# A change to a kernel

A Trainium2 kernel in raw Bass. Each change is traced through the code before it is run; then its result is given, and at the end why.

## The inputs

From the reference program:

~~~python
D_MODEL = 1024
BATCH = 1
SEQ = 1024
DEPTH = 1
DEC_BATCH = 8
DEC_SEQ = 16
PAST_LEN = 256
CHUNK = 64
EPS = 1e-6
NEG_INF = -1e30
N_HEADS_A = 8
N_KV_A = 2
GROUP_A = N_HEADS_A // N_KV_A
HEAD_DIM_A = 64
WINDOW = 128
WIN_CHUNKS = WINDOW // CHUNK
BAND = (WIN_CHUNKS + 1) * CHUNK
N_HEADS_B = 4
DK_B = 128
DV_B = 256
Q_A = N_HEADS_A * HEAD_DIM_A
KV_A = N_KV_A * HEAD_DIM_A
Q_B = N_HEADS_B * DK_B
V_B = N_HEADS_B * DV_B
D_IN = Q_A + 2 * KV_A + 2 * Q_B + 2 * V_B + 2 * D_MODEL
SPLITS = (Q_A,
          Q_A + KV_A,
          Q_A + 2 * KV_A,
          Q_A + 2 * KV_A + Q_B,
          Q_A + 2 * KV_A + 2 * Q_B,
          Q_A + 2 * KV_A + 2 * Q_B + V_B,
          Q_A + 2 * KV_A + 2 * Q_B + 2 * V_B)
N_KEYS = 128
N_EXPERTS = N_KEYS * N_KEYS
PEER_HEADS = 8
PEER_QDIM = 256
PEER_HALF = PEER_QDIM // 2
PEER_TOPK = 16
PEER_BLOCK = 128
kernel_name = 'streaming_swa_retention_peer_step'
_drawn_inputs = setup_inputs
def setup_inputs(seed: int = 0) -> dict:
    key = jax.random.key(seed)
    ks = jax.random.split(key, 20)
    f32 = jnp.float32
    def nrm(k, shape, scale):
        return jax.random.normal(k, shape, f32) * scale
    return {
        'x_prompt': nrm(ks[0], (BATCH, SEQ, D_MODEL), 1.0),
        'x_sample': nrm(ks[1], (DEC_BATCH, DEC_SEQ, D_MODEL), 1.0),
        'cache_swa_k': nrm(ks[2], (DEPTH, DEC_BATCH, WINDOW, N_KV_A, HEAD_DIM_A), 1.0),
        'cache_swa_v': nrm(ks[3], (DEPTH, DEC_BATCH, WINDOW, N_KV_A, HEAD_DIM_A), 1.0),
        'state_ret': nrm(ks[4], (DEPTH, DEC_BATCH, N_HEADS_B, DK_B, DV_B), 0.5),
        'norm_mix': 1.0 + nrm(ks[5], (DEPTH, D_MODEL), 0.01),
        'w_in': nrm(ks[6], (DEPTH, D_MODEL, D_IN), D_MODEL ** -0.5),
        'b_gate': nrm(ks[7], (DEPTH, 2 * D_MODEL), 0.02),
        'attn_sinks': nrm(ks[8], (DEPTH, N_HEADS_A), 0.5),
        'w_branch_a': nrm(ks[9], (DEPTH, Q_A, D_MODEL), Q_A ** -0.5),
        'w_branch_b': nrm(ks[10], (DEPTH, V_B, D_MODEL), V_B ** -0.5),
        'w_out': nrm(ks[11], (DEPTH, D_MODEL, D_MODEL), D_MODEL ** -0.5),
        'norm_ffn': 1.0 + nrm(ks[12], (DEPTH, D_MODEL), 0.01),
        'peer_w_q': nrm(ks[13], (DEPTH, D_MODEL, PEER_HEADS * PEER_QDIM), D_MODEL ** -0.5),
        'peer_sub_k1': nrm(ks[14], (DEPTH, N_KEYS, PEER_HALF), PEER_HALF ** -0.5),
        'peer_sub_k2': nrm(ks[15], (DEPTH, N_KEYS, PEER_HALF), PEER_HALF ** -0.5),
        'peer_u': nrm(ks[16], (DEPTH, N_EXPERTS, D_MODEL), D_MODEL ** -0.5),
        'peer_v': nrm(ks[17], (DEPTH, N_EXPERTS, D_MODEL), PEER_HEADS ** -0.5),
        'norm_final': 1.0 + nrm(ks[18], (D_MODEL,), 0.01),
    }
def setup_inputs(seed=0):
    import zlib
    import numpy as np
    out = dict(_drawn_inputs(seed))
    spreads = {}
    factors = {'norm_mix': 3.317,
     'b_gate': 5.9,
     'attn_sinks': 33.064,
     'norm_ffn': 12.088,
     'norm_final': 33.398}
    for name, (base, spread) in spreads.items():
        noise = np.random.default_rng([zlib.crc32(name.encode()), seed]).standard_normal(out[name].shape)
        drawn = base * np.exp(spread * noise) if base else spread * noise
        out[name] = jnp.asarray(drawn.astype(out[name].dtype))
    for name, factor in factors.items():
        out[name] = (out[name] * factor).astype(out[name].dtype)
    return out
~~~

## The kernel

This version passes the check below. Parts that the changes do not touch are left out, as marked.

~~~python
import math
from contextlib import ExitStack
import concourse.bass as bass
import numpy as np
from concourse import mybir
P = 128
D = 1024
KT = D // P
SEQ, DEC_B, DEC_S = 1024, 8, 16
NB = 1 + SEQ // P
CHUNK, WINDOW, EPS, NEG = 64, 128, 1e-6, -1e30
HA, KV, GRP, HD = 8, 2, 4, 64
# ... lines 13 to 16 left out
NKEY, PH, TOPK = 128, 8, 16
NEXP = NKEY * NKEY
NK = PH * TOPK
RING = 16
LOW = -3.0e38
LOG_DECAY = [math.log1p(-(2.0 ** (-5.0 - h))) for h in range(HB)]
f32 = mybir.dt.float32
u32 = mybir.dt.uint32
ALU = mybir.AluOpType
ACT = mybir.ActivationFunctionType
AX = mybir.AxisListType
def shape_tables():
# ... lines 29 to 34 left out
    row = np.arange(P)
# ... lines 36 to 47 left out
    t = {
        "ident": np.eye(P), "alibi": alibi, "alibi_s": alibi_s, "intra": intra, "intra_s": intra_s,
        "into": np.broadcast_to(into[None], (P, HB, P)), "into_s": np.broadcast_to(into_s[None], (P, HB, P)),
        "out_dec": out, "out_dec_s": out_s, "iota16": np.broadcast_to(np.arange(TOPK)[None, :], (P, TOPK)),
    }
    return {n: np.ascontiguousarray(a.reshape(P, -1).astype(np.float32)) for n, a in t.items()}
class Steps:
    def __init__(self, eng, sem, base=0):
        self.eng, self.sem, self.base, self.n = eng, sem, base, 0
    def did(self, ins):
        ins.then_inc(self.sem, 1)
        self.n += 1
    def settle(self):
# ... lines 61 to 66 stand in the diff
    with ctx:
        def sb(stack, name, shape, dt=f32):
            return stack.enter_context(nc.sbuf_tensor(name, shape, dt))
        def sem(name):
            return ctx.enter_context(nc.semaphore(name))
        def dram(name, shape, dt=f32):
            return nc.dram_tensor(name, shape, dt, kind="Internal").ap()
        z_d = dram("z_d", (NB * P, D_IN))
        x1_d = dram("x1_d", (NB * P, D))
        h2_d = dram("h2_d", (NB * P, D))
        idx_d = dram("idx_d", (NB * P, NK), u32)
        gate_d = dram("gate_d", (NB * P, NK))
        ps = ctx.enter_context(nc.psum_tensor("ps", [P, 8, 512], f32))
        ident = sb(ctx, "ident", [P, P])
        s_const = sem("s_const")
        def bank(b, n=1):
            return ps[:, b:b + n, :].rearrange("p b n -> p (b n)")
        def rows(ap, blk):
            return ap[bass.ds(blk * P, P), :] if not isinstance(blk, int) else ap[blk * P:(blk + 1) * P, :]
        s_xt, s_x, s_g = sem("s_xt"), sem("s_x"), sem("s_g")
        s_w = [sem(f"s_w{i}") for i in range(2)]
        s_ssq, s_ms, s_sq, s_rstd, s_xg = sem("s_ssq"), sem("s_ms"), sem("s_sq"), sem("s_rstd"), sem("s_xg")
        s_mm = sem("s_mm")
        s_zact, s_zdve = sem("s_zact"), sem("s_zdve")
        s_zst = [sem(f"s_zst{i}") for i in range(2)]
        s_zfree = [sem(f"s_zfree{i}") for i in range(2)]
        s_pool, s_sp = sem("s_pool"), sem("s_sp")
        AB = 6
        with ExitStack() as a:
# ... lines 96 to 100 left out
            ssq = sb(a, "ssq", [P, NB])
# ... lines 102 to 105 left out
            with nc.Block() as block:
                @block.sync
                def _(sp):
                    sp.dma_start(gm[:], t["norm_mix"]).then_inc(s_g, 16)
                    for k in range(KT):
                        sp.dma_start(xg[:, k, :], t["x_t"][k * P:(k + 1) * P, :]).then_inc(s_xt, 16)
                    sp.dma_start(xn[:], t["x"].rearrange("(b p) d -> p b d", p=P)).then_inc(s_x, 16)
                    sp.dma_start(ident[:], t["ident"]).then_inc(s_const, 16)
                    sp.sem_inc(s_zfree[0], 1)
                    sp.sem_inc(s_zfree[1], 1)
                    with sp.Fori(0, WT // 2) as i:
                        for p in range(2):
                            sp.wait_ge(s_zact, NB * i + (5 if p == 0 else 9) + AB // 2)
                            sp.sem_inc(s_sp, 1)
                            sp.wait_ge(s_zdve, NB * i + (4 if p == 0 else 9) + AB // 2)
                            sp.sem_inc(s_sp, 1)
                            sp.dma_start(z_t[:, :, bass.ds((2 * i + p) * WC, WC)], zo[:, p]).then_inc(s_zst[p], 16)
                            sp.wait_ge(s_zst[p], 16 * i + 16)
                            sp.sem_inc(s_zfree[p], 1)
                @block.gpsimd
                def _(g):
                    for p in range(2):
                        g.dma_start(w[:, p].rearrange("p k c -> p (k c)"), t["w_in"][p * P:(p + 1) * P, :]).then_inc(s_w[p], 16)
                    with g.Fori(1, WT // 2) as i:
                        for p in range(2):
                            g.wait_ge(s_mm, NB * (2 * i + p - 1))
                            g.sem_inc(s_pool, 1)
                            g.dma_start(w[:, p].rearrange("p k c -> p (k c)"),
                                        t["w_in"][bass.ds((2 * i + p) * P, P), :]).then_inc(s_w[p], 16)
                @block.scalar
                def _(act):
                    act.wait_ge(s_x, 16)
                    for b in range(NB):
                        if b >= 2:
                            act.wait_ge(s_ssq, b - 1)
                        S.activation(junk[:, b % 2, :], xn[:, b, :], ACT.Square, accum_out=ssq[:, b:b + 1]).then_inc(s_ssq, 1)
                    act.wait_ge(s_ms, 1)
                    S.activation(rstd[:], ssq[:], ACT.Sqrt).then_inc(s_sq, 1)
                    act.wait_ge(s_rstd, 1)
                    act.sem_inc(s_zact, AB // 2)
                    with act.Fori(0, WT // 2) as i:
                        for n in range(0, 2 * NB, 2):
                            if n in (0, 10):
                                act.wait_ge(s_zfree[n // NB], i + 1)
                            act.wait_ge(s_mm, 2 * NB * i + n + 1)
                            S.activation(zo[:, n // NB, n % NB, :], ps[:, n % AB, 0:WC], ACT.Copy,
                                         scale=rstd[:, n % NB:n % NB + 1]).then_inc(s_zact, 1)
                @block.vector
                def _(v):
                    v.wait_ge(s_g, 16)
                    for k in range(KT):
                        v.wait_ge(s_xt, 16 * KT)
# ... lines 158 to 172 left out
                def _(pe):
                    pe.wait_ge(s_xg, KT)
                    with pe.Fori(0, WT // 2) as i:
                        for n in range(2 * NB):
                            p, b = n // NB, n % NB
                            if b == 0:
                                pe.wait_ge(s_w[p], 16 * i + 16)
                            pe.wait_ge(s_zdve if n % 2 else s_zact, NB * i + n // 2 + 1)
                            for k in range(KT):
                                mm = T.matmul(ps[:, n % AB, 0:WC], xg[:, k, b * P:(b + 1) * P], w[:, p, k, :],
                                              start=(k == 0), stop=(k == KT - 1))
                            mm.then_inc(s_mm, 1)
# ... lines 185 to 191 left out
        s_vstep, s_qbd, s_tab = sem("b_dve_step"), sem("b_qbd"), sem("b_prompt_tables")
        with ExitStack() as b_:
            Z = sb(b_, "Z", [P, D_IN])
            X = sb(b_, "X", [P, D])
# ... lines 196 to 237 left out
            c_ = ExitStack()
# ... lines 239 to 354 left out
                V.tensor_tensor(X[:], X[:], bank(6, 2), ALU.add).then_inc(s["x1"], 1)
# ... lines 356 to 361 left out
            with nc.Block() as block:
                @block.sync
                def _(sp):
# ... lines 365 to 413 left out
                def _(pe):
# ... lines 415 to 492 left out
                def _(act):
# ... lines 494 to 496 left out
                    S.activation(kbT[:].rearrange("p h n -> p (h n)"), bank(2), ACT.Copy).then_inc(s["qkv"], 1)
                    act_exps(act, 0, WINDOW + DEC_S)
                    act.wait_ge(s["pt"], 1)
                    S.activation(PT[:, :, 0, :], bank(0, 2).rearrange("p (b n) -> p b n", b=DEC_B), ACT.Copy).then_inc(s["ptc"], 1)
                    act_tail(act, 0)
                    with act.Fori(1, NB) as blk:
                        act.wait_ge(s["t1"], blk + 1)
                        S.activation(qaT[:].rearrange("p h n -> p (h n)"), bank(0), ACT.Copy)
                        S.activation(kbT[:].rearrange("p h n -> p (h n)"), bank(2), ACT.Copy).then_inc(s["qkv"], 1)
                        act_exps(act, blk, 2 * P)
                        act.wait_ge(s["pt"], blk + 1)
                        S.activation(PT[:, 0:4].rearrange("p h c n -> p (h c n)"), bank(0, 2), ACT.Copy).then_inc(s["ptc"], 1)
                        act_tail(act, blk)
                @block.vector
                def _(v):
# ... lines 512 to 520 left out
                    V.tensor_copy(qbT[:].rearrange("p h n -> p (h n)"), bank(1)).then_inc(s_qbd, 1)
# ... lines 522 to 524 left out
                    V.tensor_tensor(diag, bank(1).rearrange("p (h b n) -> p h b n", h=HB, b=DEC_B),
                                    into_s[:].rearrange("p h (b n) -> p h b n", b=DEC_B), ALU.mult).then_inc(s_qm, 1)
# ... lines 527 to 540 left out
                    V.tensor_copy(PT[0:DEC_S, :, 1, :], ps[0:DEC_S, 2:4, :].rearrange("p c (b n) -> p (c b) n", n=P)).then_inc(s["ptc"], 1)
                    v.wait_ge(s["oat"], 1)
                    V.tensor_copy(oaT[:].rearrange("p j n -> p (j n)"), bank(4)).then_inc(s["oatc"], 1)
                    v.wait_ge(s["st"], 1)
                    V.tensor_tensor(atm[:].rearrange("p h n -> p (h n)"), bank(5), intra_s[:].rearrange("p h n -> p (h n)"), ALU.mult).then_inc(s["atm"], 1)
                    v.wait_ge(s["ro"], 1)
                    for h in range(HB):
                        v.wait_ge(s_smm, h + 1)
                        V.scalar_tensor_tensor(st_s[:, h].rearrange("p b n -> p (b n)"), st_s[:, h].rearrange("p b n -> p (b n)"),
                                               math.exp(DEC_S * LOG_DECAY[h]), bank(0, 4), ALU.mult, ALU.add).then_inc(s_supd, 1)
# ... lines 551 to 556 left out
                    with v.Fori(1, NB) as blk:
                        step = Steps(v, s_vstep, 1 + (blk - 1) * DVE_B)
# ... lines 559 to 566 left out
                        V.tensor_copy(qbT[:].rearrange("p h n -> p (h n)"), bank(1))
                        V.tensor_copy(kaT[:, 1], ps[:, 3, 0:P]).then_inc(s["qkv"], 1)
                        v.wait_ge(s["scores"], blk + 1)
                        sc = ps[:, 4:8, :].rearrange("p b (h n) -> p (b h) n", h=2)
                        V.scalar_tensor_tensor(Pr[:, :, P:], sc[:, :, P:], HD ** -0.5, alibi[:, :, P:], ALU.mult, ALU.add)
                        V.scalar_tensor_tensor(Pr[:, :, 0:P], sc[:, :, 0:P], HD ** -0.5, alibi_c[:], ALU.mult, ALU.add).then_inc(s["sm_s"], 1)
                        dve_softmax(v, blk, 2 * P, sink[:], step)
                        dve_probs(v, blk, 2 * P)
                        v.wait_ge(s["pt"], blk + 1)
                        V.tensor_copy(PT[:, 4:8].rearrange("p h c n -> p (h c n)"), bank(2, 2)).then_inc(s["ptc"], 1)
                        v.wait_ge(s["st"], blk + 1)
                        V.tensor_tensor(atm[:].rearrange("p h n -> p (h n)"), bank(5), intra[:].rearrange("p h n -> p (h n)"), ALU.mult).then_inc(s["atm"], 1)
                        v.wait_ge(s["oat"], blk + 1)
                        V.tensor_copy(oaT[:].rearrange("p j n -> p (j n)"), bank(4)).then_inc(s["oatc"], 1)
                        V.tensor_copy(kaT[:, 0], kaT[:, 1])
                        V.tensor_copy(va[:, 0], va[:, 1])
                        V.tensor_copy(alibi_c[:], alibi[:, :, 0:P]).then_inc(s["keep"], 1)
                        v.wait_ge(s["kvp"], blk)
                        for h in range(HB):
                            q = V.scalar_tensor_tensor(st[:, h, :], st[:, h, :], math.exp(P * LOG_DECAY[h]),
                                                       ps[:, 2 + h // 2, (h % 2) * DV:(h % 2 + 1) * DV], ALU.mult, ALU.add)
# ... lines 588 to 596 stand in the diff
            io = sb(c_, "io", [P, TOPK])
            H = sb(c_, "H", [P, D])
            hT = sb(c_, "hT", [P, KT, P])
            Q = sb(c_, "Q", [P, 16, P])
            qT = sb(c_, "qT", [P, 16, P])
            SC = sb(c_, "SC", [P, 16, NKEY])
            VV = sb(c_, "VV", [P, 16, TOPK])
            II = sb(c_, "II", [P, 16, TOPK], u32)
            IF = sb(c_, "IF", [P, 16, TOPK])
            CA = sb(c_, "CA", [P, PH, TOPK * TOPK])
            BV = sb(c_, "BV", [P, PH, TOPK])
            BP = sb(c_, "BP", [P, PH, TOPK], u32)
            AU = sb(c_, "AU", [P, 2, NK], u32)
            AF = sb(c_, "AF", [P, 2, NK])
            I12 = sb(c_, "I12", [P, 2, NK])
# ... lines 612 to 860 stand in the diff
    i = {n: np.asarray(a) for n, a in inputs.items()}
    x = np.concatenate([i["x_sample"].reshape(P, D), i["x_prompt"].reshape(SEQ, D)], 0)
    pair = [h for j in range(GRP) for h in (j, GRP + j)]
    w_in = i["w_in"][0]
    w_in = np.concatenate([w_in[:, :HA * HD].reshape(D, HA, HD)[:, pair].reshape(D, HA * HD), w_in[:, HA * HD:]], 1)
    sinks = i["attn_sinks"][0]
    a = {
        "x": x, "x_t": x.T,
        "w_in": w_in.reshape(KT, P, WT, WC).transpose(2, 1, 0, 3).reshape(WT * P, KT * WC),
        "norm_mix": i["norm_mix"][0].reshape(KT, P).T,
        "b_gate": i["b_gate"], "norm_ffn": i["norm_ffn"], "norm_final": i["norm_final"].reshape(1, D),
        "sinks": sinks.reshape(1, HA), "sinks_rows": np.repeat(sinks, DEC_S).reshape(P, 1),
        "cache_kt": i["cache_swa_k"].reshape(DEC_B * WINDOW, P).T,
# ... lines 874 to 877 left out
        "peer_w_q": i["peer_w_q"][0], "sub_k1t": i["peer_sub_k1"][0].T, "sub_k2t": i["peer_sub_k2"][0].T,
        "peer_u": i["peer_u"][0], "peer_v": i["peer_v"][0],
# ... lines 880 to 895 left out
~~~

## The check

Each version is built for the chip and then run in the instruction-level simulator with its race detector on. The run must end, and the outputs must be finite and agree with the reference within bounds. A version can fail by a data race, a semaphore race, a deadlock, NaN or inf, wrong values, a read of memory that it has not written, or a refusal by the build. The simulator fills memory that was never written with NaN and refuses most reads of bytes that still belong to an earlier tile. The race detector takes semaphore waits and drains, with what follows from them, as order. Queue order serves between TensorE's matmuls and transposes, except in the row-tile case below; on another engine it does not order a compute instruction's write after an earlier compute instruction's read, whatever the distance. It also counts as data races, when nothing orders them, two engines on one PSUM bank and 32-partition quadrant, reads included; two matmuls from different row tiles of one tiling mode into one bank and quadrant; and two Pool instructions in which different Q7 cores both read or both write the same 16 partitions, the cores being counted from each operand's start partition. A wait on an engine's compute instruction covers its earlier compute instructions. Most reads of SBUF or PSUM bytes last written under another tensor's name are refused, padding included.

## Change 1, to the kernel above

~~~diff
--- before.py
+++ after.py
@@ -61,6 +61,7 @@
         self.eng.wait_ge(self.sem, self.base + self.n)
 DVE_B = 2
 DVE_C = 15
+STEPS_C = 1 + (NB - 1) * DVE_B
 def trunk_kernel(nc, t, o):
     V, S, G, T = nc.vector, nc.scalar, nc.gpsimd, nc.tensor
     ctx = ExitStack()
@@ -588,9 +589,13 @@
                         q.then_inc(s["stn"], 1)
                         dve_tail(v, blk, step)
                         assert step.n == DVE_B, step.n
-        names = "hld ht htc q qc qt qtc sc scc v1 cand b2 ab abf i1 idxf idx gd ge gs gr gate gst".split()
-        c = {n: sem("c_" + n) for n in names}
-        s_cw, s_cgate = sem("c_weights"), sem("c_gate_steps")
+        c = {n: sem("c_" + n) for n in "hld ht hcp htc q qc qt qtc sc scc v1 cand b2 ab abf idxf idx gd ge gsum gr gate".split()}
+        d = {n: sem("d_" + n) for n in "x1 nf freed gelu act wgt accz y ssq ms sq r yo yst issued ixd pool gtc".split()}
+        s_cw, s_cgate = sem("c_weights"), sem("c_carry")
+        s_ring = [sem(f"d_ring{i}") for i in range(RING)]
+        UG = NK // PH
+        ORDER = [("u", 0)] + [x for g in range(1, PH) for x in (("u", g), ("v", g - 1))] + [("v", PH - 1)]
+        USES = 2 * NK // RING
         with ExitStack() as c_:
             wq = sb(c_, "wq", [P, KT, PH * 256])
             kt = sb(c_, "kt", [P, 2, NKEY])
@@ -612,249 +617,273 @@
             IX = sb(c_, "IX", [P, NK], u32)
             GT = sb(c_, "GT", [P, PH, TOPK])
             GS = sb(c_, "GS", [P, PH])
+            ring = sb(c_, "ring", [P, RING, D])
+            X1 = sb(c_, "X1", [P, D])
+            H2 = sb(c_, "H2", [P, D])
+            IXD = sb(c_, "IXD", [P, NK], u32)
+            GD = sb(c_, "GD", [P, NK])
+            DOT = sb(c_, "DOT", [P, NK])
+            GE = sb(c_, "GE", [P, NK])
+            WG = sb(c_, "WG", [P, NK])
+            ACC = sb(c_, "ACC", [P, 2, D])
+            nf = sb(c_, "nf", [P, D])
+            m4 = sb(c_, "m4", [P, 4])
+            def pe_keys(pe, blk):
+                pe.wait_ge(c["hld"], 16 * blk + 16)
+                pe.wait_ge(c["v1"], blk + 1)
+                for k in range(KT):
+                    mm = T.transpose(ps[:, k // 4, (k % 4) * P:(k % 4 + 1) * P], H[:, k * P:(k + 1) * P], ident[:])
+                mm.then_inc(c["ht"], 1)
+                pe.wait_ge(c["htc"], blk + 1)
+                for n in range(4):
+                    for k in range(KT):
+                        mm = T.matmul(bank(4 + n), hT[:, k, :], wq[:, k, n * 512:(n + 1) * 512], start=(k == 0), stop=(k == KT - 1))
+                    mm.then_inc(c["q"], 1)
+                pe.wait_ge(c["qc"], 2 * blk + 2)
+                for n in range(16):
+                    mm = T.transpose(ps[:, n // 4, (n % 4) * P:(n % 4 + 1) * P], Q[:, n, :], ident[:])
+                mm.then_inc(c["qt"], 1)
+                pe.wait_ge(c["qtc"], 2 * blk + 2)
+                for n in range(16):
+                    mm = T.matmul(ps[:, 4 + n // 4, (n % 4) * P:(n % 4 + 1) * P], qT[:, n, :], kt[:, n % 2, :], start=True, stop=True)
+                mm.then_inc(c["sc"], 1)
+            def act_keys_first(act, blk):
+                act.wait_ge(c["ht"], blk + 1)
+                S.activation(hT[:].rearrange("p k n -> p (k n)"), bank(0, 2), ACT.Copy).then_inc(c["htc"], 1)
+                act.wait_ge(c["q"], 4 * blk + 2)
+                S.activation(Q[:, 0:8].rearrange("p k n -> p (k n)"), bank(4, 2), ACT.Copy).then_inc(c["qc"], 1)
+            def act_keys_second(act, blk):
+                act.wait_ge(c["q"], 4 * blk + 4)
+                S.activation(Q[:, 8:16].rearrange("p k n -> p (k n)"), bank(6, 2), ACT.Copy).then_inc(c["qc"], 1)
+                act.wait_ge(c["qt"], blk + 1)
+                for i in range(2):
+                    S.activation(qT[:, 8 * i:8 * i + 8].rearrange("p k n -> p (k n)"), bank(2 * i, 2), ACT.Copy).then_inc(c["qtc"], 1)
+                act.wait_ge(c["sc"], blk + 1)
+                act.wait_ge(c["scc"], blk + 1)
+                S.activation(SC[:].rearrange("p k n -> p (k n)"), bank(4, 4), ACT.Copy).then_inc(c["v1"], 1)
+            def act_gates(act, blk):
+                act.wait_ge(c["gd"], blk + 1)
+                S.activation(GT[:], GT[:], ACT.Exp).then_inc(c["ge"], 1)
+            def act_gelu(act, blk, grp):
+                act.wait_ge(d["act"], PH * blk + grp + 1)
+                cols = slice(grp * UG, (grp + 1) * UG)
+                S.activation(GE[:, cols], DOT[:, cols], ACT.Gelu_apprx_tanh).then_inc(d["gelu"], 1)
+            def act_norm(act, blk):
+                act.wait_ge(d["y"], blk + 1)
+                S.activation(ACC[:, 1], ACC[:, 0], ACT.Square, accum_out=m4[:, 0:1]).then_inc(d["ssq"], 1)
+                act.wait_ge(d["ms"], blk + 1)
+                S.activation(m4[:, 2:3], m4[:, 1:2], ACT.Sqrt).then_inc(d["sq"], 1)
+            def pool_gathers(g, blk):
+                g.wait_ge(d["ixd"], blk + 1)
+                g.sem_inc(d["pool"], 1)
+                for n in range(2 * NK):
+                    kind, grp = ORDER[n // UG]
+                    if n % 4 == 0:
+                        g.wait_ge(d["freed"], 2 * NK * blk + n + 4)
+                        g.sem_inc(d["pool"], 1)
+                    k = grp * UG + n % UG
+                    gather = g.indirect_dma_start(ring[:, n % RING, :], None, t["peer_u"] if kind == "u" else t["peer_v"],
+                                                  bass.IndirectOffsetOnAxis(ap=IXD[:, k:k + 1], axis=0),
+                                                  engine_sem=d["issued"] if n == 2 * NK - 1 else None)
+                    gather.then_inc(s_ring[n % RING], 16)
+            def carry(v):
+                v.sem_inc(s_cgate, 1)
+            def dve_maxima(vals, src, lo, n, step):
+                for i in range(n):
+                    q = V.max(vals[:, i, lo:lo + 8], src[:, i, :])
+                step.did(q)
+            def dve_places(pos, vals, src, lo, n):
+                for i in range(n):
+                    q = V.max_index(pos[:, i, lo:lo + 8], vals[:, i, lo:lo + 8], src[:, i, :])
+                return q
+            def dve_replace(vals, src, n, step):
+                for i in range(n):
+                    q = V.match_replace(src[:, i, :], vals[:, i, 0:8], src[:, i, :], LOW)
+                step.did(q)
+            PARTS = 20
+            def dve_keys(part, v, blk, step):
+                if part == 0:
+                    v.wait_ge(c["v1"], blk + 2)
+                elif part in (6, 11):
+                    v.wait_ge(c["cand"] if part == 6 else c["b2"], blk + 1)
+                elif part == 5:
+                    v.wait_ge(c["scc"], blk + 2)
+                elif part == 12:
+                    v.wait_ge(c["abf"], blk + 1)
+                elif part != 19:
+                    step.settle()
+                if part < 11:
+                    carry(v)
+                oh = CA[:].rearrange("p h (k i) -> p (h k) i", i=TOPK)
+                oh4 = CA[:].rearrange("p h (k i) -> p h k i", i=TOPK)
+                if part in (0, 3):
+                    dve_maxima(VV, SC, 0 if part == 0 else 8, 16, step)
+                elif part == 1:
+                    step.did(dve_places(II, VV, SC, 0, 16))
+                elif part == 2:
+                    dve_replace(VV, SC, 16, step)
+                elif part == 4:
+                    dve_places(II, VV, SC, 8, 16).then_inc(c["scc"], 1)
+                elif part == 5:
+                    step.did(V.tensor_copy(IF[:], II[:]))
+                    V.tensor_tensor(CA[:].rearrange("p h (i j) -> p h i j", i=TOPK),
+                                    VV[:, 0::2, :].unsqueeze(3).to_broadcast([P, PH, TOPK, TOPK]),
+                                    VV[:, 1::2, :].unsqueeze(2).to_broadcast([P, PH, TOPK, TOPK]), ALU.add).then_inc(c["cand"], 1)
+                elif part in (6, 9):
+                    dve_maxima(BV, CA, 0 if part == 6 else 8, PH, step)
+                elif part == 7:
+                    step.did(dve_places(BP, BV, CA, 0, PH))
+                elif part == 8:
+                    dve_replace(BV, CA, PH, step)
+                elif part == 10:
+                    dve_places(BP, BV, CA, 8, PH).then_inc(c["b2"], 1)
+                elif part == 11:
+                    v.wait_ge(d["gtc"], blk + 1)
+                    V.tensor_tensor(GT[:], BV[:], BV[:, :, 0:1].to_broadcast([P, PH, TOPK]), ALU.subtract).then_inc(c["gd"], 1)
+                    bp = BP[:].rearrange("p h k -> p (h k)")
+                    V.tensor_scalar(AU[:, 0], bp, 4, None, ALU.logical_shift_right)
+                    V.tensor_scalar(AU[:, 1], bp, 15, None, ALU.bitwise_and).then_inc(c["ab"], 1)
+                    v.wait_ge(c["ab"], blk + 1)
+                    V.tensor_copy(AF[:], AU[:]).then_inc(c["abf"], 1)
+                elif part in (12, 15):
+                    step.did(V.tensor_tensor(oh, AF[:, (part - 12) // 3, :].unsqueeze(2).to_broadcast([P, NK, TOPK]),
+                                             io[:].unsqueeze(1).to_broadcast([P, NK, TOPK]), ALU.is_equal))
+                elif part in (13, 16):
+                    step.did(V.tensor_tensor(oh4, oh4, IF[:, (part - 13) // 3::2, :].unsqueeze(2).to_broadcast([P, PH, TOPK, TOPK]), ALU.mult))
+                elif part in (14, 17):
+                    step.did(V.tensor_reduce(I12[:, (part - 14) // 3, :], oh, op=ALU.add, axis=AX.X))
+                elif part == 18:
+                    V.scalar_tensor_tensor(I12[:, 0, :], I12[:, 0, :], float(NKEY), I12[:, 1, :], ALU.mult, ALU.add).then_inc(c["idxf"], 1)
+                    v.wait_ge(c["idxf"], blk + 1)
+                    V.tensor_copy(IX[:], I12[:, 0, :]).then_inc(c["idx"], 1)
+                elif part == 19:
+                    v.wait_ge(c["ge"], blk + 1)
+                    V.tensor_reduce(GS[:], GT[:], op=ALU.add, axis=AX.X).then_inc(c["gsum"], 1)
+                    v.wait_ge(c["gsum"], blk + 1)
+                    V.reciprocal(GS[:], GS[:]).then_inc(c["gr"], 1)
+                    v.wait_ge(c["gr"], blk + 1)
+                    V.tensor_tensor(GT[:], GT[:], GS[:].unsqueeze(2).to_broadcast([P, PH, TOPK]), ALU.mult).then_inc(c["gate"], 1)
+            def dve_hand_over(v, blk):
+                v.wait_ge(c["hld"], 16 * blk + 16)
+                V.tensor_copy(H2[:], H[:]).then_inc(c["hcp"], 1)
+                v.wait_ge(c["gate"], blk + 1)
+                V.tensor_copy(GD[:], GT[:].rearrange("p h k -> p (h k)")).then_inc(d["gtc"], 1)
+            def dve_hand_over_places(v, blk):
+                v.wait_ge(c["idx"], blk + 1)
+                V.tensor_copy(IXD[:], IX[:]).then_inc(d["ixd"], 1)
+            FIRST_PART = 7
+            def dve_experts(v, blk, more):
+                if more:
+                    step = Steps(v, s_vstep, STEPS_C + DVE_C * (blk + 1))
+                v.wait_ge(c["hcp"], blk + 1)
+                v.wait_ge(d["gtc"], blk + 2)
+                for n in range(2 * NK):
+                    kind, grp = ORDER[n // UG]
+                    k = grp * UG + n % UG
+                    if more and n % (UG // 2) == 0:
+                        part = n // (UG // 2) - FIRST_PART
+                        if 0 <= part < PARTS:
+                            dve_keys(part, v, blk + 1, step)
+                    if kind == "v" and n % UG == 0:
+                        cols = slice(grp * UG, (grp + 1) * UG)
+                        v.wait_ge(d["gelu"], PH * blk + grp + 1)
+                        V.tensor_tensor(WG[:, cols], GE[:, cols], GD[:, cols], ALU.mult).then_inc(d["wgt"], 1)
+                        v.wait_ge(d["wgt"], PH * blk + grp + 1)
+                        if more and grp == PH - 1:
+                            dve_hand_over(v, blk + 1)
+                    if more and n == 2 * NK - UG // 2:
+                        v.wait_ge(d["issued"], blk + 1)
+                        dve_hand_over_places(v, blk + 1)
+                    row = ring[:, n % RING, :]
+                    v.wait_ge(s_ring[n % RING], USES * 16 * blk + 16 * (n // RING + 1))
+                    if kind == "u":
+                        V.tensor_tensor_reduce(out=row, in0=row, in1=H2[:], scale=1.0, scalar=0.0, op0=ALU.mult,
+                                               op1=ALU.add, accum_out=DOT[:, k:k + 1]).then_inc(d["freed"], 1)
+                        if n % UG == UG - 1:
+                            v.wait_ge(d["freed"], 2 * NK * blk + RING + n + 1)
+                            v.sem_inc(d["act"], 1)
+                    elif k < 2:
+                        V.tensor_scalar(ACC[:, k], row, WG[:, k:k + 1], None, ALU.mult).then_inc(d["freed"], 1)
+                    else:
+                        v.wait_ge(d["freed"], 2 * NK * blk + RING + n - 1)
+                        V.scalar_tensor_tensor(ACC[:, k % 2], row, WG[:, k:k + 1], ACC[:, k % 2], ALU.mult, ALU.add).then_inc(d["freed"], 1)
+                v.wait_ge(d["freed"], 2 * NK * blk + RING + 2 * NK)
+                V.tensor_tensor(ACC[:, 0], ACC[:, 0], ACC[:, 1], ALU.add).then_inc(d["accz"], 1)
+                v.wait_ge(d["accz"], blk + 1)
+                v.wait_ge(d["x1"], 16 * blk + 16)
+                V.tensor_tensor(ACC[:, 0], ACC[:, 0], X1[:], ALU.add).then_inc(d["y"], 1)
+                v.wait_ge(d["ssq"], blk + 1)
+                V.tensor_scalar(m4[:, 1:2], m4[:, 0:1], 1.0 / D, EPS, ALU.mult, ALU.add).then_inc(d["ms"], 1)
+                v.wait_ge(d["sq"], blk + 1)
+                V.reciprocal(m4[:, 3:4], m4[:, 2:3]).then_inc(d["r"], 1)
+                v.wait_ge(d["r"], blk + 1)
+                V.scalar_tensor_tensor(X1[:], ACC[:, 0], m4[:, 3:4], nf[:], ALU.mult, ALU.mult).then_inc(d["yo"], 1)
             with nc.Block() as block:
                 @block.sync
                 def _(sp):
+                    sp.dma_start(H[:], rows(h2_d, 0)).then_inc(c["hld"], 16)
                     for k in range(KT):
                         sp.dma_start(wq[:, k], t["peer_w_q"][k * P:(k + 1) * P, :]).then_inc(s_cw, 16)
                     sp.dma_start(kt[:, 0], t["sub_k1t"]).then_inc(s_cw, 16)
                     sp.dma_start(kt[:, 1], t["sub_k2t"]).then_inc(s_cw, 16)
                     sp.dma_start(io[:], t["iota16"]).then_inc(s_cw, 16)
-                    sp.dma_start(H[:], rows(h2_d, 0)).then_inc(c["hld"], 16)
+                    sp.dma_start(nf[:], t["norm_final"].to_broadcast([P, D])).then_inc(d["nf"], 16)
+                    sp.dma_start(X1[:], rows(x1_d, 0)).then_inc(d["x1"], 16)
                     with sp.Fori(1, NB) as blk:
                         sp.wait_ge(c["ht"], blk)
+                        sp.wait_ge(c["hcp"], blk)
                         sp.dma_start(H[:], rows(h2_d, blk)).then_inc(c["hld"], 16)
-                        sp.wait_ge(c["gate"], blk)
-                        sp.wait_ge(c["idx"], blk)
-                        sp.dma_start(rows(idx_d, blk - 1), IX[:]).then_inc(c["gst"], 16)
-                        sp.dma_start(rows(gate_d, blk - 1), GT[:].rearrange("p h k -> p (h k)")).then_inc(c["gst"], 16)
-                    sp.wait_ge(c["gate"], NB)
-                    sp.wait_ge(c["idx"], NB)
-                    sp.dma_start(rows(idx_d, NB - 1), IX[:]).then_inc(c["gst"], 16)
-                    sp.dma_start(rows(gate_d, NB - 1), GT[:].rearrange("p h k -> p (h k)")).then_inc(c["gst"], 16)
-                    sp.wait_ge(c["gst"], 32 * NB)
+                        sp.wait_ge(d["yo"], blk)
+                        sp.dma_start(rows(o["y"], blk - 1), X1[:]).then_inc(d["yst"], 16)
+                        sp.wait_ge(d["yst"], 16 * blk)
+                        sp.dma_start(X1[:], rows(x1_d, blk)).then_inc(d["x1"], 16)
+                    sp.wait_ge(d["yo"], NB)
+                    sp.dma_start(rows(o["y"], NB - 1), X1[:]).then_inc(d["yst"], 16)
+                    sp.wait_ge(d["yst"], 16 * NB)
                 @block.tensor
                 def _(pe):
                     pe.wait_ge(s_cw, 16 * (KT + 3))
                     with pe.Fori(0, NB) as blk:
-                        pe.wait_ge(c["hld"], 16 * blk + 16)
-                        for k in range(KT):
-                            mm = T.transpose(ps[:, k // 4, (k % 4) * P:(k % 4 + 1) * P], H[:, k * P:(k + 1) * P], ident[:])
-                        mm.then_inc(c["ht"], 1)
-                        pe.wait_ge(c["htc"], blk + 1)
-                        pe.wait_ge(c["v1"], blk + 1)
-                        for n in range(4):
-                            for k in range(KT):
-                                mm = T.matmul(bank(4 + n), hT[:, k, :], wq[:, k, n * 512:(n + 1) * 512], start=(k == 0), stop=(k == KT - 1))
-                            mm.then_inc(c["q"], 1)
-                        pe.wait_ge(c["qc"], 2 * blk + 2)
-                        for n in range(16):
-                            mm = T.transpose(ps[:, n // 4, (n % 4) * P:(n % 4 + 1) * P], Q[:, n, :], ident[:])
-                        mm.then_inc(c["qt"], 1)
-                        pe.wait_ge(c["qtc"], 2 * blk + 2)
-                        for n in range(16):
-                            mm = T.matmul(ps[:, 4 + n // 4, (n % 4) * P:(n % 4 + 1) * P], qT[:, n, :], kt[:, n % 2, :], start=True, stop=True)
-                        mm.then_inc(c["sc"], 1)
+                        pe_keys(pe, blk)
                 @block.scalar
                 def _(act):
                     act.sem_inc(c["v1"], 1)
-                    with act.Fori(0, NB) as blk:
-                        act.wait_ge(c["ht"], blk + 1)
-                        S.activation(hT[:].rearrange("p k n -> p (k n)"), bank(0, 2), ACT.Copy).then_inc(c["htc"], 1)
-                        act.wait_ge(c["q"], 4 * blk + 2)
-                        S.activation(Q[:, 0:8].rearrange("p k n -> p (k n)"), bank(4, 2), ACT.Copy).then_inc(c["qc"], 1)
-                        act.wait_ge(c["q"], 4 * blk + 4)
-                        S.activation(Q[:, 8:16].rearrange("p k n -> p (k n)"), bank(6, 2), ACT.Copy).then_inc(c["qc"], 1)
-                        act.wait_ge(c["qt"], blk + 1)
-                        for i in range(2):
-                            S.activation(qT[:, 8 * i:8 * i + 8].rearrange("p k n -> p (k n)"), bank(2 * i, 2), ACT.Copy).then_inc(c["qtc"], 1)
-                        act.wait_ge(c["sc"], blk + 1)
-                        act.wait_ge(c["scc"], blk + 1)
-                        S.activation(SC[:].rearrange("p k n -> p (k n)"), bank(4, 4), ACT.Copy).then_inc(c["v1"], 1)
-                        act.wait_ge(c["gd"], blk + 1)
-                        S.activation(GT[:], GT[:], ACT.Exp).then_inc(c["ge"], 1)
+                    act_keys_first(act, 0)
+                    act_keys_second(act, 0)
+                    act_gates(act, 0)
+                    with act.Fori(0, NB - 1) as blk:
+                        act_keys_first(act, blk + 1)
+                        act_gelu(act, blk, 0)
+                        act_keys_second(act, blk + 1)
+                        for grp in range(1, 5):
+                            act_gelu(act, blk, grp)
+                        act_gates(act, blk + 1)
+                        for grp in range(5, PH):
+                            act_gelu(act, blk, grp)
+                        act_norm(act, blk)
+                    for grp in range(PH):
+                        act_gelu(act, NB - 1, grp)
+                    act_norm(act, NB - 1)
                 @block.vector
                 def _(v):
                     v.sem_inc(c["scc"], 1)
-                    def top16(width, n, src, vals, pos, step):
-                        for i in range(n):
-                            q = V.max(vals[:, i, 0:8], src[:, i, :])
-                        step.did(q)
-                        step.settle()
-                        v.sem_inc(s_cgate, 1)
-                        for i in range(n):
-                            q = V.max_index(pos[:, i, 0:8], vals[:, i, 0:8], src[:, i, :])
-                        step.did(q)
-                        step.settle()
-                        v.sem_inc(s_cgate, 1)
-                        for i in range(n):
-                            q = V.match_replace(src[:, i, :], vals[:, i, 0:8], src[:, i, :], LOW)
-                        step.did(q)
-                        step.settle()
-                        v.sem_inc(s_cgate, 1)
-                        for i in range(n):
-                            q = V.max(vals[:, i, 8:16], src[:, i, :])
-                        step.did(q)
-                        step.settle()
-                        v.sem_inc(s_cgate, 1)
-                        for i in range(n):
-                            q = V.max_index(pos[:, i, 8:16], vals[:, i, 8:16], src[:, i, :])
-                        return q
-                    with v.Fori(0, NB) as blk:
-                        step = Steps(v, s_vstep, 1 + (NB - 1) * DVE_B + blk * DVE_C)
-                        v.wait_ge(c["v1"], blk + 2)
-                        v.sem_inc(s_cgate, 1)
-                        q = top16(NKEY, 16, SC, VV, II, step)
-                        q.then_inc(c["scc"], 1)
-                        v.wait_ge(c["scc"], blk + 2)
-                        step.did(V.tensor_copy(IF[:], II[:]))
-                        V.tensor_tensor(CA[:].rearrange("p h (i j) -> p h i j", i=TOPK),
-                                        VV[:, 0::2, :].unsqueeze(3).to_broadcast([P, PH, TOPK, TOPK]),
-                                        VV[:, 1::2, :].unsqueeze(2).to_broadcast([P, PH, TOPK, TOPK]), ALU.add).then_inc(c["cand"], 1)
-                        v.wait_ge(c["cand"], blk + 1)
-                        v.sem_inc(s_cgate, 1)
-                        q = top16(TOPK * TOPK, PH, CA, BV, BP, step)
-                        q.then_inc(c["b2"], 1)
-                        v.wait_ge(c["b2"], blk + 1)
-                        bp = BP[:].rearrange("p h k -> p (h k)")
-                        V.tensor_scalar(AU[:, 0], bp, 4, None, ALU.logical_shift_right)
-                        V.tensor_scalar(AU[:, 1], bp, 15, None, ALU.bitwise_and).then_inc(c["ab"], 1)
-                        v.wait_ge(c["ab"], blk + 1)
-                        V.tensor_copy(AF[:], AU[:]).then_inc(c["abf"], 1)
-                        v.wait_ge(c["abf"], blk + 1)
-                        for f in range(2):
-                            oh = CA[:].rearrange("p h (k i) -> p (h k) i", i=TOPK)
-                            step.did(V.tensor_tensor(oh, AF[:, f, :].unsqueeze(2).to_broadcast([P, NK, TOPK]),
-                                                     io[:].unsqueeze(1).to_broadcast([P, NK, TOPK]), ALU.is_equal))
-                            step.settle()
-                            oh4 = CA[:].rearrange("p h (k i) -> p h k i", i=TOPK)
-                            step.did(V.tensor_tensor(oh4, oh4, IF[:, f::2, :].unsqueeze(2).to_broadcast([P, PH, TOPK, TOPK]), ALU.mult))
-                            step.settle()
-                            step.did(V.tensor_reduce(I12[:, f, :], oh, op=ALU.add, axis=AX.X))
-                            step.settle()
-                        V.scalar_tensor_tensor(I12[:, 0, :], I12[:, 0, :], float(NKEY), I12[:, 1, :], ALU.mult, ALU.add).then_inc(c["idxf"], 1)
-                        v.wait_ge(c["idxf"], blk + 1)
-                        v.wait_ge(c["gs"], blk + 1)
-                        V.tensor_copy(IX[:], I12[:, 0, :]).then_inc(c["idx"], 1)
-                        V.tensor_tensor(GT[:], BV[:], BV[:, :, 0:1].to_broadcast([P, PH, TOPK]), ALU.subtract).then_inc(c["gd"], 1)
-                        v.wait_ge(c["ge"], blk + 1)
-                        V.tensor_reduce(GS[:], GT[:], op=ALU.add, axis=AX.X).then_inc(c["i1"], 1)
-                        v.wait_ge(c["i1"], blk + 1)
-                        V.reciprocal(GS[:], GS[:]).then_inc(c["gr"], 1)
-                        v.wait_ge(c["gr"], blk + 1)
-                        V.tensor_tensor(GT[:], GT[:], GS[:].unsqueeze(2).to_broadcast([P, PH, TOPK]), ALU.mult).then_inc(c["gate"], 1)
-                        assert step.n == DVE_C, step.n
-                @block.gpsimd
-                def _(g):
-                    g.sem_inc(c["gs"], 1)
-                    with g.Fori(1, NB) as blk:
-                        g.wait_ge(c["gst"], 32 * blk)
-                        g.sem_inc(c["gs"], 1)
-        s_ring = [sem(f"d_ring{i}") for i in range(RING)]
-        d = {n: sem("d_" + n) for n in "ld freed gelu act wgt accz y ssq ms sq r yo yst pool steps".split()}
-        UG = 16
-        order = [("u", g) for g in range(1)]
-        for g in range(1, NK // UG):
-            order += [("u", g), ("v", g - 1)]
-        order += [("v", NK // UG - 1)]
-        with ExitStack() as d_:
-            ring = sb(d_, "ring", [P, RING, D])
-            X1 = sb(d_, "X1", [P, D])
-            H2 = sb(d_, "H2", [P, D])
-            IXD = sb(d_, "IXD", [P, NK], u32)
-            GD = sb(d_, "GD", [P, NK])
-            DOT = sb(d_, "DOT", [P, NK])
-            GE = sb(d_, "GE", [P, NK])
-            WG = sb(d_, "WG", [P, NK])
-            ACC = sb(d_, "ACC", [P, 2, D])
-            nf = sb(d_, "nf", [P, D])
-            sq = sb(d_, "sq", [P, D])
-            m4 = sb(d_, "m4", [P, 4])
-            with nc.Block() as block:
-                @block.sync
-                def _(sp):
-                    sp.dma_start(nf[:], t["norm_final"].to_broadcast([P, D])).then_inc(d["pool"], 16)
-                    def load(blk):
-                        sp.dma_start(IXD[:], rows(idx_d, blk)).then_inc(d["ld"], 16)
-                        sp.dma_start(H2[:], rows(h2_d, blk)).then_inc(d["ld"], 16)
-                        sp.dma_start(GD[:], rows(gate_d, blk)).then_inc(d["ld"], 16)
-                    load(0)
-                    sp.dma_start(X1[:], rows(x1_d, 0)).then_inc(d["ld"], 16)
-                    with sp.Fori(1, NB) as blk:
-                        sp.wait_ge(d["yo"], blk)
-                        sp.dma_start(rows(o["y"], blk - 1), ACC[:, 0]).then_inc(d["yst"], 16)
-                        load(blk)
-                        sp.wait_ge(d["yst"], 16 * blk)
-                        sp.dma_start(X1[:], rows(x1_d, blk)).then_inc(d["ld"], 16)
-                    sp.wait_ge(d["yo"], NB)
-                    sp.dma_start(rows(o["y"], NB - 1), ACC[:, 0]).then_inc(d["yst"], 16)
-                    sp.wait_ge(d["yst"], 16 * NB)
+                    v.sem_inc(d["gtc"], 1)
+                    v.sem_inc(d["freed"], RING)
+                    v.wait_ge(s_cw, 16 * (KT + 3))
+                    v.wait_ge(d["nf"], 16)
+                    step = Steps(v, s_vstep, STEPS_C)
+                    for part in range(PARTS):
+                        dve_keys(part, v, 0, step)
+                    assert step.n == DVE_C, step.n
+                    dve_hand_over(v, 0)
+                    dve_hand_over_places(v, 0)
+                    with v.Fori(0, NB - 1) as blk:
+                        dve_experts(v, blk, True)
+                    dve_experts(v, NB - 1, False)
                 @block.gpsimd
                 def _(g):
                     with g.Fori(0, NB) as blk:
-                        g.wait_ge(d["ld"], 64 * blk + 64)
-                        g.sem_inc(d["steps"], 1)
-                        n = 0
-                        for kind, grp in order:
-                            for k in range(grp * UG, grp * UG + UG):
-                                if n % 4 == 0:
-                                    g.wait_ge(d["freed"], 2 * NK * blk + n + 4)
-                                    g.sem_inc(d["steps"], 1)
-                                g.indirect_dma_start(ring[:, n % RING, :], None, t["peer_u"] if kind == "u" else t["peer_v"],
-                                                     bass.IndirectOffsetOnAxis(ap=IXD[:, k:k + 1], axis=0)).then_inc(s_ring[n % RING], 16)
-                                n += 1
-                @block.scalar
-                def _(act):
-                    with act.Fori(0, NB) as blk:
-                        for grp in range(NK // UG):
-                            act.wait_ge(d["act"], (NK // UG) * blk + grp + 1)
-                            S.activation(GE[:, grp * UG:(grp + 1) * UG], DOT[:, grp * UG:(grp + 1) * UG], ACT.Gelu_apprx_tanh).then_inc(d["gelu"], 1)
-                        act.wait_ge(d["y"], blk + 1)
-                        S.activation(sq[:], ACC[:, 0], ACT.Square, accum_out=m4[:, 0:1]).then_inc(d["ssq"], 1)
-                        act.wait_ge(d["ms"], blk + 1)
-                        S.activation(m4[:, 2:3], m4[:, 1:2], ACT.Sqrt).then_inc(d["sq"], 1)
-                @block.vector
-                def _(v):
-                    v.sem_inc(d["freed"], RING)
-                    v.wait_ge(d["pool"], 16)
-                    with v.Fori(0, NB) as blk:
-                        v.wait_ge(d["ld"], 64 * blk + 64)
-                        n = 0
-                        for kind, grp in order:
-                            if kind == "v":
-                                v.wait_ge(d["gelu"], (NK // UG) * blk + grp + 1)
-                                V.tensor_tensor(WG[:, grp * UG:(grp + 1) * UG], GE[:, grp * UG:(grp + 1) * UG],
-                                                GD[:, grp * UG:(grp + 1) * UG], ALU.mult).then_inc(d["wgt"], 1)
-                                v.wait_ge(d["wgt"], (NK // UG) * blk + grp + 1)
-                            for k in range(grp * UG, grp * UG + UG):
-                                row = ring[:, n % RING, :]
-                                v.wait_ge(s_ring[n % RING], (2 * NK // RING) * 16 * blk + 16 * (n // RING + 1))
-                                if kind == "u":
-                                    q = V.tensor_tensor_reduce(out=row, in0=row, in1=H2[:], scale=1.0, scalar=0.0,
-                                                               op0=ALU.mult, op1=ALU.add, accum_out=DOT[:, k:k + 1])
-                                    q.then_inc(d["freed"], 1)
-                                    if k % UG == UG - 1:
-                                        v.wait_ge(d["freed"], 2 * NK * blk + RING + n + 1)
-                                        v.sem_inc(d["act"], 1)
-                                else:
-                                    acc = ACC[:, k % 2]
-                                    if k < 2:
-                                        q = V.tensor_scalar(acc, row, WG[:, k:k + 1], None, ALU.mult)
-                                    else:
-                                        v.wait_ge(d["freed"], 2 * NK * blk + RING + n - 1)
-                                        q = V.scalar_tensor_tensor(acc, row, WG[:, k:k + 1], acc, ALU.mult, ALU.add)
-                                    q.then_inc(d["freed"], 1)
-                                n += 1
-                        v.wait_ge(d["freed"], 2 * NK * blk + RING + 2 * NK)
-                        V.tensor_tensor(ACC[:, 0], ACC[:, 0], ACC[:, 1], ALU.add).then_inc(d["accz"], 1)
-                        v.wait_ge(d["accz"], blk + 1)
-                        V.tensor_tensor(ACC[:, 0], ACC[:, 0], X1[:], ALU.add).then_inc(d["y"], 1)
-                        v.wait_ge(d["ssq"], blk + 1)
-                        V.tensor_scalar(m4[:, 1:2], m4[:, 0:1], 1.0 / D, EPS, ALU.mult, ALU.add).then_inc(d["ms"], 1)
-                        v.wait_ge(d["sq"], blk + 1)
-                        V.reciprocal(m4[:, 3:4], m4[:, 2:3]).then_inc(d["r"], 1)
-                        v.wait_ge(d["r"], blk + 1)
-                        V.scalar_tensor_tensor(ACC[:, 0], ACC[:, 0], m4[:, 3:4], nf[:], ALU.mult, ALU.mult).then_inc(d["yo"], 1)
+                        pool_gathers(g, blk)
 def kernel(**inputs):
     import concourse.bacc as bacc
     from concourse.bass_utils import run_bass_kernel_spmd
~~~

### Trace

1. The hunks in order.
   - `STEPS_C` names the step count after phase b.
   - Semaphores: `c` gains `hcp` and `gsum` and loses `i1`, `gs`, `gst`. `d` gains `x1`, `nf`, `issued`, `ixd`, `gtc` and loses `ld`, `steps`.
   - Tensors of the expert phase (`ring`, `X1`, `H2`, `IXD` and others) now sit in `c_` beside `wq`, `Q`, `SC`; `sq` is gone.
   - Key work is cut into 20 parts, interleaved on VectorE with the experts of the previous block. ACT and SP loops are merged. `idx_d` and `gate_d` are no longer used for passing data.

2. Space. Large tensors in bytes per partition: `wq` 65536 and `ring` 65536 give 131072. `H`, `hT` add 8192; `Q`, `qT`, `SC`, `CA` add 32768; `X1`, `H2`, `nf` add 12288; `ACC` adds 8192: 192512. `kt`, `VV`, `II`, `IF`, `AU`, `AF`, `I12` add 7168; `BV`, `BP`, `IX`, `GT` add 2048; `IXD`, `GD`, `DOT`, `GE`, `WG` add 2560; `ident` 512; `io`, `GS`, `m4` 112. The total is 204912. The Trainium skill's SBUF page gives about 208 KiB usable, so about 7,900 bytes remain. The `b_` stack is closed by indentation.

3. Do the step counts match? `step.did` runs in parts 0, 1, 2, 3, 5, 6, 7, 8, 9, 12 to 17: 15, equal to `DVE_C`. Base for block 0 is `STEPS_C` = 17, for block 1 it is 32, for block 8 it is 137. In the loop, part = n/8 - 7, so part 0 falls at n=56, part 11 at n=144, part 19 at n=208. All twenty run, and each settle waits on the latest did.

4. Hazards inside the key parts. Part 2 replaces in `SC` after settling part 1. Part 4 ends the `SC` reads with `scc`; ACT waits `scc >= blk+1` before refilling. Part 5 waits `scc >= blk+2`, which covers `II`. Part 6 waits `cand`, part 11 waits `b2`, so `CA` may be overwritten in part 12 after `abf`. Part 15 overwrites `oh` after the settle of part 14's reduce. Part 18 settles part 17. `BV` read for `gd` is covered by the later wait on `ab`. No pair is left open.

5. `GT`: could part 11 for block 1 overwrite gates not yet copied? `v.wait_ge(d["gtc"], blk + 1)` asks for 2; the initial 1 plus `dve_hand_over(0)` gives 2. The `GT` reads are done by then. Part 19 waits `ge` before reading ACT's `Exp`, then `gsum` and `gr`.

6. `H2` and `GD`: the handover runs at n=240 (`("v", 7)`). The last `H2` reads are u7, n=208 to 223, and v6 waits `freed` to n-1 at n=224 onward, which covers them. `GD` is last read by the group 7 product, whose `wgt` is waited on just before. `dve_experts` waits `hcp` and `gtc >= blk+2` before n=0.

7. `H`: SP loads row blk after `ht >= blk` and `hcp >= blk`, so both readers are done and both had waited on the previous `hld` count. No increment of `hld` can meet the wrong wait.

8. `IXD`: at n=248 VectorE waits `issued >= blk+1`. The signal is on gather 255, whose last gate (n=252) needs `freed` 256*blk+256. Before row 248 is consumed VectorE has given 16+256*blk+248 = 256*blk+264. No cycle. Does the signal protect the index reads? It is attached by `engine_sem=d["issued"]` to the Pool instruction that makes the descriptors, and a wait on it covers earlier Pool gathers; the skill's DMA page puts SWDGE descriptor generation on the Q7 cores. The argument's internals are not printed, so this rests on its evident purpose.

9. Ring slots: gather n to n+3 of a block waits n+4, meaning n+4-16 rows consumed, exactly the slot's previous use. At block 1, n=0, it needs 244 rows of block 0, and slot 0's last use is row 240. Counts: `USES` = 16, so slot 0's first wait in block 1 is 256+16, its seventeenth gather. Correct. Each increment follows the `freed` that follows the previous wait.

10. Does ACT deadlock against VectorE? For block 0 in the loop ACT copies the first keys, then gelu 0 (needs row 15), then `act_keys_second(1)`, whose `scc >= 2` came from block 0's part 4. VectorE wants `v1 >= 3` only at n=56. Gelu 4 needs row 127; `gd` comes at n=144, before which only gelu up to 3 is wanted (n=128). Gelu 4 is wanted at n=160, gelu 5 at n=192, `ge` at n=208. All are met. PE waits `v1 >= blk+1`, already given. The last block runs with `more` False and only gelu and norm.

11. SP chain: iteration 1 loads `H`, then waits `yo >= 1`, stores and reloads `X1`. Iteration 2's `H` load needs `ht` and `hcp` of 2, met during experts 0; it feeds keys 2, wanted in experts 1. VectorE reaches `d["x1"]` only at the end of experts 1. No cycle.

12. PSUM: ACT reads banks 4 and 5 after two `q` counts while PE fills 6 and 7. Transposes into 0 to 3 follow `qc`, the score products into 4 to 7 follow `qtc`. The next block's transposes into 0 and 1 follow `v1`, which covers ACT's `qT` copies. No shared bank.

13. New junk output: ACT squares `ACC[:, 0]` into `ACC[:, 1]`. It waits `y`, after `accz` was waited for, so VectorE's read of the second half is complete. VectorE waits `ssq` before going on, so the next block's k=1 write is ordered. The next k=0 write of `ACC[:, 0]` comes after a `freed` wait at n=15, which covers the final read.

14. `X1` now holds the output: `yo` write follows `ssq`, hence the read for `y`. The store waits `yo`, the reload waits `yst`, and the next read waits `x1 >= 16*blk+16`. `m4` columns are ordered by `y`, `sq` and `r`. `DOT` is rewritten only after every gelu has been waited for, `WG` after the final `freed` wait, `GE` after the `act` signal that follows `wgt`.

15. Setup: VectorE waits `s_cw` 176 (11 loads) for `io`, and `nf` 16. `DOT`, `GE`, `WG`, `IXD` are each written under their own names before use. Row values, group order and accumulation parity are those of the removed loops, so values should agree.

16. Weighing: no fault is found. The riskiest access is the overwrite of `IXD` while the last gathers' data is still in flight; it is closed by `v.wait_ge(d["issued"], blk + 1)`, subject to what `engine_sem` signals. Space is next, with nearly 8 KiB left. The forecast is a pass.

Verdict before the run: it passes the check (chance of passing: 82 in 100).

### Result

The version failed with a data race.

~~~text
RaceCondition: Single-core race (core 0)
WRITE(IXD) without proper synchronization with prior op READ(IXD) that updates d_ring8 to 256, but this WRITE only waited on d_ring8 >= 240.
Prior Instruction I-4617 :  PL DMACopy out=[dt.float32@ring_set+8192:[[16384, 128], [1, 1024]]] in=[dt.float32@in_peer_v_set:[[1024, 16384], [1, 1024]], dt.uint32@IXD_set+120:[[128, 128], [1, 1]], R[Pool_last_index_4615]] queue=qPoolDynamic mode=Copy oob_is_err=True cce_op=AluOpType.bypass single_packet=False ant_dge_precooked=False  update:S[d_ring8]+=16
Current Instruction I-2855 : DVE TensorCopy wait:S[c_idx]>=R[DVE_tmp_1709] out=[dt.uint32@IXD_set:[[128, 128], [1, 128]]] in=[dt.uint32@IX_set:[[128, 128], [1, 128]]]  update:S[d_ixd]++1
~~~

## Trying a fix

The prior instruction reads `IXD_set+120` and writes ring element 8192, which is slot 8. Index 120 belongs to group 7 of `v`, so this is gather 240 + 8 = 248. Its completion raises `d_ring8` to 256. The current instruction is the `IXD` copy in `dve_hand_over_places`, placed before row 248 is consumed. VectorE's latest slot 8 wait is row 232's, 16 * 15 = 240. The change put only `v.wait_ge(d["issued"], blk + 1)` between them, and the check does not accept it as covering gather 248's index read. Gathers 249 to 255 are equally open. The repair can supply the completions of gathers 248 to 255. Waiting for them just before the copy keeps the early hand-over, which moving it past the row loop would lose. `issued` then serves nothing.

~~~diff
--- before.py
+++ after.py
@@ -591,5 +591,5 @@
                         assert step.n == DVE_B, step.n
         c = {n: sem("c_" + n) for n in "hld ht hcp htc q qc qt qtc sc scc v1 cand b2 ab abf idxf idx gd ge gsum gr gate".split()}
-        d = {n: sem("d_" + n) for n in "x1 nf freed gelu act wgt accz y ssq ms sq r yo yst issued ixd pool gtc".split()}
+        d = {n: sem("d_" + n) for n in "x1 nf freed gelu act wgt accz y ssq ms sq r yo yst ixd pool gtc".split()}
         s_cw, s_cgate = sem("c_weights"), sem("c_carry")
         s_ring = [sem(f"d_ring{i}") for i in range(RING)]
@@ -684,6 +684,5 @@
                     k = grp * UG + n % UG
                     gather = g.indirect_dma_start(ring[:, n % RING, :], None, t["peer_u"] if kind == "u" else t["peer_v"],
-                                                  bass.IndirectOffsetOnAxis(ap=IXD[:, k:k + 1], axis=0),
-                                                  engine_sem=d["issued"] if n == 2 * NK - 1 else None)
+                                                  bass.IndirectOffsetOnAxis(ap=IXD[:, k:k + 1], axis=0))
                     gather.then_inc(s_ring[n % RING], 16)
             def carry(v):
@@ -793,5 +792,6 @@
                             dve_hand_over(v, blk + 1)
                     if more and n == 2 * NK - UG // 2:
-                        v.wait_ge(d["issued"], blk + 1)
+                        for m in range(n, 2 * NK):
+                            v.wait_ge(s_ring[m % RING], USES * 16 * blk + 16 * USES)
                         dve_hand_over_places(v, blk + 1)
                     row = ring[:, n % RING, :]
~~~

Slots 8 to 15 are awaited at 256 * (blk + 1), the counts of gathers 248 to 255; earlier rows already awaited theirs. The new risk is a cycle, but the last gate needs `freed` 256 * blk + 256 and VectorE has given 256 * blk + 264. The next increment of these slots follows later `freed` counts, so no semaphore race appears. Space is unchanged. A fault hidden behind block 0's hand-over remains possible, yet a pass is likely. Chance of passing: 87 in 100.

The patched version passed the check.

The run confirms that awaiting gathers 248 to 255 before the copy orders it, with no cycle and no hidden fault in the check; the patched version was not run on a chip. Removing `engine_sem` was not tested alone. The patch removes the race that the check reports, but where `more` is true row 248 can no longer be consumed before gathers 249 to 255 land. "only" overlooks `v.wait_ge(c["idx"], blk + 1)`, which orders no gather.

## Why change 1 failed

The message settles the rule: for this check a gather's read of its offsets ends with the gather's own `s_ring` increment. Before the change, `load(blk)` refilled `IXD` after `sp.wait_ge(d["yo"], blk)`, which follows every row's ring wait.

Chip harm is unclear, because what `engine_sem` signals is not printed here.

The trace in hindsight. Step 8 went wrong. It met the right lines, then took `engine_sem=d["issued"]` as a signal after which the offsets were free, extended it to "earlier Pool gathers", and admitted that this rested on "its evident purpose". The trace did not test the assumption that issuing ends a DMA's read. The printed check takes "semaphore waits and drains" as order, and the Trainium skill's DMA page gives the full completion increment as the author's ordering. The patched version relies on that increment.

Step 16 did name this overwrite as the riskiest access, but called it closed. The space total and step counts recount correctly.

To carry over. When a prefetch overwrites the offset tile of indirect DMAs, check that a completion wait or an explicit drain, with what follows from them, covers every gather that reads those columns; a signal that the gathers were issued does not count as the end of their index reads for this checker.
